# A change to a kernel

A Trainium2 kernel in raw Bass. Each change is traced through the code before it is run; then its result is given, and at the end why.

## The inputs

From the reference program:

~~~python
D_MODEL = 1024
BATCH = 1
SEQ = 128
DEPTH = 2
DEC_BATCH = 1
DEC_SEQ = 256
PAST_LEN = 128
GRID_W = 64
MOD_CHUNKS = 6
EPS = 1e-6
POOL_WIDTH = D_MODEL // 2
POOL_GROUPS = 4
POOL_GROUP_W = POOL_WIDTH // POOL_GROUPS
POOL_WINDOWS = (2, 4, 8, 16)
N_Q_HEADS = 8
N_KV_HEADS = 2
GQA_GROUP = N_Q_HEADS // N_KV_HEADS
HEAD_DIM = 64
ATTN_WIDTH = N_Q_HEADS * HEAD_DIM
KV_WIDTH = N_KV_HEADS * HEAD_DIM
WINDOW = 128
BLOCK = 128
ROPE_BASE = 10000.0
ATTN_SCALE = HEAD_DIM ** -0.5
SSD_HEADS = 16
SSD_HEADDIM = 64
SSD_INNER = SSD_HEADS * SSD_HEADDIM
SSD_GROUPS = 2
HEADS_PER_GROUP = SSD_HEADS // SSD_GROUPS
D_STATE = 128
CONV_W = 5
CHUNK = 128
CONV_CH = SSD_INNER + 2 * SSD_GROUPS * D_STATE
N_BRANCH = 3
D_FF = 4 * D_MODEL
IN_SIZES = (POOL_WIDTH, ATTN_WIDTH, KV_WIDTH, KV_WIDTH, SSD_INNER, CONV_CH, 2 * SSD_HEADS, N_BRANCH * D_MODEL)
IN_COLS = sum(IN_SIZES)
kernel_name = "hybrid_pool_swa_ssd_prefix_dit_step"
~~~

The reference program's inputs, by name, type and shape:

~~~text
x_prompt: float32 [1, 128, 1024]
x_sample: float32 [1, 256, 1024]
cache_k: float32 [1, 2, 128, 2, 64]
cache_v: float32 [1, 2, 128, 2, 64]
state_ssd: float32 [1, 2, 2, 16, 64, 128]
c: float32 [1, 1024]
c_ctx: float32 [1024]
w_mod: float32 [2, 1024, 6144]
b_mod: float32 [2, 6144]
norm1_g: float32 [2, 1024]
norm2_g: float32 [2, 1024]
w_in: float32 [2, 1024, 6944]
pool_w: float32 [2, 4, 128, 128]
pool_scale: float32 [2, 512]
w_pool_o: float32 [2, 512, 1024]
q_norm_g: float32 [2, 64]
k_norm_g: float32 [2, 64]
attn_sink: float32 [2, 8]
w_attn_o: float32 [2, 512, 1024]
conv_w: float32 [2, 5, 1536]
conv_b: float32 [2, 1536]
dt_bias: float32 [2, 2, 16]
a_log: float32 [2, 2, 16]
d_skip: float32 [2, 16]
ssd_norm_g: float32 [2, 1024]
w_ssd_o: float32 [2, 1024, 1024]
w_out: float32 [2, 1024, 1024]
w_mlp1: float32 [2, 1024, 4096]
w_mlp2: float32 [2, 4096, 1024]
~~~

## The kernel

This version passes the check below. Parts that the changes do not touch are left out, as marked.

~~~python
from contextlib import ExitStack
import numpy as np
import concourse.bass as bass
from concourse import mybir
F32 = mybir.dt.float32
F32R = mybir.dt.float32r
ALU = mybir.AluOpType
ACT = mybir.ActivationFunctionType
AX_X = mybir.AxisListType.X
P = 128
D = 1024
KT = D // P
DEPTH = 2
CTX = 128
LAT = 256
T = CTX + LAT
# ... lines 17 to 37 left out
CVW = CTX + 2 + LAT
PPW = 8 + CTX + 8 + LAT + 8
SEG = ((0, CTX), (CTX, T))
# ... lines 41 to 47 left out
    def run(l, name, n, first=0):
# ... lines 49 to 69 left out
ORDER = unit_order()
UNIT = {u: n for n, u in enumerate(ORDER)}
RAW = 8
WS = 4
STEP_ENDS, LOADS, SPLIT = [], [], []
# ... lines 75 to 81 left out
SPLIT_AT = {u: n for n, u in enumerate(SPLIT)}
def tile_banks():
    banks, used = {}, {0: None, 1: None, 2: None, 3: None}
    lru = [0, 1, 2, 3]
    def claim(tile, among=(0, 1, 2, 3)):
        b = next(x for x in lru if x in among)
        lru.remove(b)
        lru.append(b)
        banks[tile] = (b, used[b])
        used[b] = tile
# ... lines 92 to 117 left out
BANKS = tile_banks()
# ... lines 119 to 160 left out
def backbone_step(nc, consts, x_prompt, x_sample, cache_k, cache_v, state_ssd, c, c_ctx, w_mod, b_mod, norm1_g,
# ... lines 162 to 184 left out
    with ExitStack() as ctx:
        def sb(name, shape, dt=F32):
            return ctx.enter_context(nc.sbuf_tensor(name, shape, dt))
        def sb_two_types(name, name_r, shape):
            offset = (nc.sbuf_base + 31) // 32 * 32
            return sb(name, shape), nc.alloc_sbuf_tensor_at(name_r, shape, F32R, offset=offset)
        def sem(name):
            return ctx.enter_context(nc.semaphore(name))
        slots = [sb_two_types(f"raw{i}", f"wlo{i}", [P, 1024]) for i in range(RAW)]
        raw, wlo = [r[:] for r, _ in slots], [w[:] for _, w in slots]
# ... lines 195 to 204 stand in the diff
        blo += [lo[:] for _, lo in gate2_blo]
        arena_g = sb("arena_g", [P, 4 * T + KT * T])
        arena_s = sb("arena_s", [P, 7680])
        xbuf = sb("xbuf", [P, TT, INNER])
        bc_cm = sb("bc_cm", [P, 4, CVW])
        b_tm = sb("b_tm", [P, TT, 2 * P])
        cbs = sb("cbs", [P, TT, P])
        cst = sb("cst", [P, CONST_COLS])
        tri_r = sb("tri_r", [P, 2, P], F32R)
        mask_r = sb("mask_r", [P, 3, P], F32R)
        tb = sb("tb", [P, 4, 392])
        rows_a = sb("rows_a", [100, P])
        rows_b = sb("rows_b", [48, P])
        pcols = sb("pcol", [P, DEPTH, 148])
        pw = sb("pw", [P, 4, P])
        bcast = sb("bcast", [P, 216])
        kvc = sb("kvc", [P, 2, P])
        modcs = sb("modc", [P, DEPTH, 48, 2])
        coefs = sb("coef", [P, DEPTH, 2, KT, 2])
        csil = sb("csil", [P, 2, KT])
        c4 = sb("c4", [P, KT * 60])
        dts = sb("dts", [P, 14, TT * 2 * SH])
# ... lines 227 to 230 left out
        small = sb("small", [P, 112])
        bank = [ctx.enter_context(nc.psum_tensor(f"bank{i}", [P, 512], F32)) for i in range(4)]
        seg_ps = ctx.enter_context(nc.psum_tensor("seg_ps", [P, 2, 512], F32))
        y_ps = ctx.enter_context(nc.psum_tensor("y_ps", [P, 2, 512], F32))
        aux = y_ps[:, 1, :]
        ybank = y_ps[:, 0, :]
# ... lines 237 to 242 left out
        comb, eps = const("comb"), const("eps")
        tri = (upper, lower)
        qkT_at = (seg_ps[:, 0, :], seg_ps[:, 1, :], ybank, aux, seg_ps[:, 0, :])
        crow = arena_s[0:16, 0:P]
        modrow = arena_s[:, 4096 + 4 * PPW:4096 + 4 * PPW + 512]
        gate = [arena_g[:, k * T:(k + 1) * T] for k in range(4)]
        merged = arena_g[:, 4 * T:].rearrange("p (k t) -> p k t", k=KT)
# ... lines 250 to 252 left out
        ew = arena_s[:, 0:2048].rearrange("p (b h i) -> p b h i", b=2, h=HG)
        dtx = arena_s[:, 2048:3072].rearrange("p (d n) -> p d n", d=2)
        dtxd = arena_s[:, 3072:4096].rearrange("p (d n) -> p d n", d=2)
        st = arena_s[:, 4096:6144].rearrange("p (d n) -> p d n", d=4)
        stage = arena_s[:, 6144:7680].rearrange("p (d n) -> p d n", d=3)
        qT = arena_s[:, 0:1536].rearrange("p (h t) -> p h t", h=4)
        kT = arena_s[:, 1536:2560].rearrange("p (h t) -> p h t", h=2)
        prob = arena_s[:, 2560:3328].rearrange("p (h t) -> p h t", h=2)
        kdup = arena_s[:, 2560:3584].rearrange("p (n c) -> p n c", n=4)
        probT = arena_s[:, 3328:4096].rearrange("p (h t) -> p h t", h=2)
        pu = arena_s[:, 4096:4096 + 4 * PPW].rearrange("p (g t) -> p g t", g=4)
# ... lines 264 to 269 stand in the diff
            return (pcol[:, 0:60].rearrange("p (w j) -> p w j", w=CONV_W), pcol[:, 60:72], pcol[:, 72:80], pcol[:, 80:88],
                    pcol[:, 88:92], pcol[:, 92:100], pcol[:, 100:148])
        qg, kg, sink = bcast[:, 0:64], bcast[:, 64:128], bcast[:, 128:136]
        dtb, alog, dskip = bcast[:, 136:168], bcast[:, 168:200], bcast[:, 200:216]
        (dtr, dtv, dta, dte, dtw, dtl, dtm, dtd, dtf, adt, acs, eac, etot, wdec) = [dts[:, i] for i in range(14)]
        nsink, nmax, nbias, sadd, sexp = (small[:, 0:8], small[:, 8:10], small[:, 10:12], small[:, 12:14],
                                          small[:, 14:16])
# ... lines 277 to 282 stand in the diff
                                                               sem("column_loaded"))
        tri_ready, ctrans, csil_ready, c4_ready = (sem("tri_ready"), sem("ctrans"), sem("csil_ready"),
                                                              sem("c4_ready"))
# ... lines 286 to 288 left out
        modrow_ready, modcol_done, modc_ready = sem("modrow_ready"), sem("modcol_done"), sem("modc_ready")
        t_ready, h_hi, h_ready = sem("t_ready"), sem("h_hi"), sem("h_ready")
        x_wo, x_mlp = sem("x_wo"), sem("x_mlp")
# ... lines 292 to 310 left out
                                                            sem("ydiag_done"), sem("y_free"))
        state_loaded, state_staged, state_out = sem("state_loaded"), sem("state_staged"), sem("state_out")
        zs_ready, yz_ready, ysq_ready, yn_ready, ytrans, ssd_hi, ssd_ready = (sem("zs_ready"), sem("yz_ready"),
# ... lines 314 to 320 stand in the diff
        kv_out, out_staged, out_stored, ytm_done = sem("kv_out"), sem("out_staged"), sem("out_stored"), sem("ytm_done")
        dve_link, pool_link, kvd_ready, act_free = sem("dve_link"), sem("pool_link"), sem("kvd_ready"), sem("act_free")
        block = ctx.enter_context(nc.Block())
        def step_end(l, name, i, m=None):
            u = UNIT[l, name, i]
            return STEP_ENDS[u] if m is None else STEP_ENDS[u] - STEPS_OF.get(name, 2) + m + 1
        def split_end(l, name, i):
            u = UNIT[l, name, i]
            return min(len([v for v in SPLIT if v <= u]) - 1 + WS, len([v for v in SPLIT if v <= u + RAW - 2]))
        def freed(tile):
            l, name, i = tile
            if name == "kvd":
# ... lines 333 to 346 left out
                return pmix_ready, l * 4 + i + 1
            if name == "z":
                return zs_ready, l * 6 + i + 1
# ... lines 350 to 356 stand in the diff
        @block.sync
        def _(sp):
            sp.dma_start(cst[:], consts).then_inc(const_loaded, 16)
# ... lines 360 to 363 left out
            def issue(l, name, i, src, width):
                u = UNIT[l, name, i]
# ... lines 366 to 370 left out
            def wide(l, name, i, w, k0, c0):
                issue(l, name, i, w[k0:k0 + 256, c0:c0 + 512], 512)
            def tall(l, name, i, w, k0, c0):
                issue(l, name, i, w[k0:k0 + 512, c0:c0 + 256], 256)
            def mod(l, name, i):
                wide(l, name, i, w_mod_r, l * D + (i % 4) * 256, (i // 4 + (4 if name == "mod2" else 0)) * 512)
# ... lines 377 to 404 left out
            for l in range(DEPTH):
# ... lines 406 to 480 left out
                for j in range(64):
                    q, b, kh = j // 16, (j % 8) // 2, j % 2
# ... lines 483 to 488 left out
            sp.wait_ge(state_out, DEPTH * 64)
            sp.wait_ge(kv_out, DEPTH * 32)
# ... lines 491 to 495 left out
        def _(pe):
# ... lines 497 to 499 left out
            for k in range(KT):
                if k >= 4:
                    pe.wait_ge(x_mlp, k - 3)
                for t in range(TT):
                    last = nc.tensor.transpose(bank[k % 4][:, tm_cols(t)], xbuf[:, t, tm_cols(k)], ident)
                last.then_inc(xtrans, 1)
            pe.wait_ge(x_mlp, KT)
# ... lines 507 to 509 left out
            for l in range(DEPTH):
                def claim(tile):
                    b, before = BANKS[tile]
                    if before is not None:
                        signal, value = freed(before)
                        pe.wait_ge(signal, value)
                    return bank[b]
# ... lines 517 to 527 stand in the diff
                            ins = nc.tensor.matmul(dst, ul[:, k, tm_cols(m)], hi[k0 + k], start=False, stop=last and k == 3)
                        ins.then_inc(gemm_step, 1)
                def gemm_tm(name, i, cols):
                    kq = i % 4
                    uh, ul = (w.rearrange("p (k n) -> p k n", k=2)[:, :, 0:cols] for w in halves(UNIT[l, name, i]))
                    for t in range(TT):
                        tile = (l, name, 3 * (i // 4) + t)
                        dst = (claim(tile) if kq == 0 else bank[BANKS[tile][0]])[:, 0:cols]
                        for k in range(2):
                            a = 2 * kq + k
                            nc.tensor.matmul(dst, ahi[a][:, tm_cols(t)], uh[:, k, :], start=kq == 0 and k == 0, stop=False)
                            nc.tensor.matmul(dst, alo[a][:, tm_cols(t)], uh[:, k, :], start=False, stop=False)
                            ins = nc.tensor.matmul(dst, ahi[a][:, tm_cols(t)], ul[:, k, :], start=False, stop=kq == 3 and k == 1)
                        ins.then_inc(gemm_step, 1)
                def gemm_mod(of, name, i):
                    n, kq = i // 4, i % 4
                    u = UNIT[of, name, i]
# ... lines 545 to 547 left out
                    else:
                        dst = (claim((of, name, 0)) if i == 0 else bank[BANKS[of, name, 0][0]])[:]
# ... lines 550 to 567 left out
                def stats(of, norm, k_range):
                    for k in k_range:
                        pe.wait_ge(sq_ready, (of * 2 + norm) * KT + k + 1)
                        nc.tensor.matmul(ybank[:, 0:T], ones, tb[:, k % 2, 0:T], start=k == 0, stop=k == KT - 1)\
                            .then_inc(sq_used, 1)
# ... lines 573 to 585 left out
                for kq in range(4):
                    pe.wait_ge(h_ready, l * 2 * KT + 2 * kq + 2)
# ... lines 588 to 697 left out
                pe.wait_ge(modc_ready, l * 2 + 2)
# ... lines 699 to 803 left out
                for i in range(4):
                    gemm_cm("gsb", i, ahi, alo, 4 * (i % 2), i % 2 == 0, i % 2 == 1)
# ... lines 806 to 808 left out
                spare = (seg_ps[:, 0, :], seg_ps[:, 1, :], ybank, aux)
# ... lines 810 to 815 left out
                for b in range(4):
                    for kh in range(2):
                        if b == 0:
                            pe.wait_ge(ssd_ready, l * KT + 4 * kh + 4)
                        gemm_cm("so", 2 * b + kh, ahi, alo, 4 * kh, kh == 0, kh == 1)
                for b in range(4):
                    for kh in range(2):
                        if b == 0:
                            pe.wait_ge(m_ready, l * KT + 4 * kh + 4)
# ... lines 825 to 844 stand in the diff
                            gemm_cm("mlp", 16 * q + j, bhi, blo, 4 * kh, kh == 0, kh == 1)
                        if later and 16 * q + j in MOD_AT:
                            gemm_mod(l + 1, *later[MOD_AT[16 * q + j]])
                        if l + 1 < DEPTH and (q, j) == (0, 3):
                            row_transposes(l + 1)
                        if l + 1 < DEPTH and (q, j) == (1, 1):
                            mod_columns(l + 1, 0)
                        if l + 1 < DEPTH and q == 3 and j in (11, 13, 15):
                            stats(l + 1, 0, (j - 11, j - 10))
                if l + 1 < DEPTH:
                    stats(l + 1, 0, (6, 7))
            pe.wait_ge(x_mlp, (DEPTH * 4 + 1) * KT)
            for k in range(KT):
                if k >= 4:
                    pe.wait_ge(out_staged, k - 3)
                for t in range(TT):
                    ins = nc.tensor.transpose(bank[k % 4][:, tm_cols(t)], xT[:, k, tm_cols(t)], ident)
                ins.then_inc(ytm_done, 1)
        @block.scalar
        def _(act):
            act.wait_ge(const_loaded, 48)
            nc.scalar.copy(tri_r[:], cst[:, CONST["upper"][0]:CONST["lower"][1]].rearrange("p (s n) -> p s n", s=2))\
                .then_inc(tri_ready, 1)
            for n, name in enumerate(("ident", "mask1", "mask2")):
                nc.scalar.copy(mask_r[:, n, :], const(name)).then_inc(tri_ready, 1)
# ... lines 870 to 876 left out
            def weights_to(end):
                while split[0] < end:
                    n = split[0]
                    u = SPLIT[n]
                    act.wait_ge(raw_loaded[u % RAW], LOADS[u])
                    if n >= WS:
                        act.wait_ge(gemm_step, STEP_ENDS[SPLIT[n - WS]])
                    src, dst = raw[u % RAW], whi[:, n % WS, :]
                    if ORDER[u][1] == "kvd":
                        src, dst = (w.rearrange("p (k n) -> p k n", k=2)[:, :, 0:KVD_COLS] for w in (src, dst))
                    nc.scalar.copy(dst, src).then_inc(hi_ready, 1)
                    split[0] += 1
            for l in range(DEPTH):
                convw, convb, n1col, n2col, pscol, ssdcol, bmcol = columns(l)
                def ahead(name, i):
                    weights_to(split_end(l, name, i))
                def done(name, i, m=None, of=l):
                    act.wait_ge(gemm_step, step_end(of, name, i, m))
                def squares(of, norm, k):
                    if norm == 0:
                        act.wait_ge(x_mlp, of * 4 * KT + k + 1)
                    else:
                        act.wait_ge(x_wo, of * KT + k + 1)
# ... lines 900 to 912 stand in the diff
                    if of == 0 and part == 1:
                        act.wait_ge(pooled_ready, 4)
                    if of * 2 + part:
                        act.wait_ge(modcol_done, of * 2 + part)
                    src = seg_ps[:, part, :] if of else bank[BANKS[of, name, 0][0]][:]
                    nc.scalar.copy(modrow, src).then_inc(modrow_ready, 1)
# ... lines 919 to 939 stand in the diff
                for t in range(TT):
                    done("kvd", 3, t)
                    src = bank[BANKS[l, "kvd", t][0]]
                    nc.scalar.copy(qk[:, t, 512:640], src[:, 0:128])
                    nc.scalar.copy(val[:, t, :], src[:, 128:256]).then_inc(qkv_ready, 1)
                    nc.scalar.copy(dtr[:, t * 32:t * 32 + 32], src[:, 256:KVD_COLS]).then_inc(kvd_ready, 1)
                ahead("q", 3)
                for t in range(TT):
                    done("q", 3, t)
                    nc.scalar.copy(qk[:, t, 0:512], bank[BANKS[l, "q", t][0]][:]).then_inc(qkv_ready, 1)
                def conv_in(b):
                    ahead("xbc", 2 * b + 1)
                    for m in range(2):
                        j = 2 * b + m
                        done("xbc", 2 * b + 1, m)
                        if j >= 2:
                            act.wait_ge(conv_ready, l * 12 + j - 1)
                        src = bank[BANKS[l, "xbc", j][0]]
                        nc.scalar.copy(cpad[:, j % 2, 2:2 + CTX], src[:, 0:CTX])
                        nc.scalar.copy(cpad[:, j % 2, 4 + CTX:4 + T], src[:, CTX:T]).then_inc(cpad_ready, 1)
                def conv_out(b):
                    for j in (2 * b, 2 * b + 1):
                        act.wait_ge(conv_ready, l * 12 + j + 1)
                        dst = tb[:, 2 + j % 2, 0:CVW] if j < 8 else bc_cm[:, j - 8, :]
                        nc.scalar.activation(dst, tb[:, 2 + j % 2, 0:CVW], ACT.Silu).then_inc(silu_ready, 1)
                def x_copies(b):
                    for j in (2 * b, 2 * b + 1):
# ... lines 967 to 969 left out
                        nc.scalar.copy(dst, src).then_inc(xtm_ready, 1)
                act.wait_ge(pads_zeroed, (l + 1) * 6)
                for b in range(6):
# ... lines 973 to 976 left out
                    if b == 0:
                        act.wait_ge(qkss_ready, l + 1)
                        nc.scalar.activation(rsq, ssq, ACT.Sqrt, bias=eps, scale=1.0 / HD).then_inc(qkroot_ready, 1)
                for b in range(2):
                    ahead("pool", 2 * b + 1)
                    for m in range(2):
# ... lines 983 to 986 left out
                        nc.scalar.copy(pu[:, g, 16 + CTX:16 + T], src[:, CTX:T]).then_inc(pu_ready, 1)
                act.wait_ge(dt_step, l * 5 + 2)
                nc.scalar.activation(dte, dta, ACT.Exp, scale=-1.0).then_inc(dt_act, 1)
# ... lines 990 to 993 left out
                nc.scalar.copy(adt_hi[:], adt).then_inc(dt_act, 1)
# ... lines 995 to 1000 left out
                for t in range(TT):
                    act.wait_ge(qkT_done, l * 5 + t + 1)
                    nc.scalar.copy(qT[:, :, tm_cols(t)], qkT_at[t].rearrange("p (h t) -> p h t", h=4)).then_inc(qkT_ready, 1)
                for kv in range(2):
                    act.wait_ge(qkT_done, l * 5 + 4 + kv)
                    nc.scalar.copy(kT[:, kv, :], qkT_at[3 + kv]).then_inc(qkT_ready, 1)
# ... lines 1007 to 1017 left out
                def attn_round(i):
                    t, hp = i // 4, i % 4
                    act.wait_ge(pv_done, l * 12 + i + 1)
                    nc.scalar.copy(bhi[4 + hp][:, tm_cols(t)], ybank[:, 384:512]).then_inc(attn_hi, 1)
                def pool_round(g):
                    act.wait_ge(pmix_done, l * 4 + g + 1)
                    src = bank[BANKS[l, "pmix", g][0]]
                    nc.scalar.activation(bhi[g][:, :], src[:, 0:T], ACT.Copy, scale=pscol[:, g:g + 1]).then_inc(pmix_hi, 1)
# ... lines 1026 to 1053 left out
                for i in range(12):
# ... lines 1055 to 1057 left out
                    nc.scalar.copy(probT[:, :, 0:n * P], y_ps[:, :, 0:n * P]).then_inc(pT_ready, 1)
# ... lines 1059 to 1066 left out
                nc.scalar.copy(acs, aux[:, 0:96]).then_inc(acs_ready, 1)
# ... lines 1068 to 1077 left out
                def evac(g, n, dst, signal):
                    act.wait_ge(aux_done, (l * 2 + g) * 13 + n + 1)
                    nc.scalar.copy(dst, aux).then_inc(signal, 1)
# ... lines 1081 to 1108 left out
                for n in range(2):
                    ahead("z", 4 * n + 3)
                    for t in range(TT):
# ... lines 1112 to 1117 left out
                        nc.scalar.activation(dtx[:, i % 2, :], bank[BANKS[l, "z", i][0]][:], ACT.Silu).then_inc(zs_ready, 1)
                for t in range(TT):
# ... lines 1120 to 1122 left out
                    nc.scalar.activation(ew[:, t % 2].rearrange("p h i -> p (h i)"), xbuf[:, t, :], ACT.Square,
                                         accum_out=ysum[:, t:t + 1]).then_inc(ysq_ready, 1)
                ahead("gsb", 1)
                act.wait_ge(ysq_ready, (l + 1) * TT)
                nc.scalar.activation(yrs, ysum, ACT.Sqrt, bias=eps, scale=1.0 / INNER).then_inc(yroot_ready, 1)
                gate_rows("gsb", 1)
                ahead("gsb", 3)
                gate_rows("gsb", 3)
                for k in range(KT):
                    act.wait_ge(ytrans, l * KT + k + 1)
                    spare = (seg_ps[:, 0, :], seg_ps[:, 1, :], ybank, aux)[k % 4]
                    nc.scalar.activation(ahi[k][:, :], spare[:, 0:T], ACT.Copy, scale=ssdcol[:, k:k + 1]).then_inc(ssd_hi, 1)
                for b in range(4):
                    ahead("so", 2 * b + 1)
# ... lines 1137 to 1150 stand in the diff
                    for b in range(4):
                        ahead("mlp", 16 * q + 2 * b + 1)
# ... lines 1153 to 1165 stand in the diff
                        ahead("mlp", 16 * q + 8 + 2 * b + 1)
                        if l + 1 < DEPTH and q == 3:
                            squares(l + 1, 0, 2 * b)
                            squares(l + 1, 0, 2 * b + 1)
            for k in range(KT):
                act.wait_ge(ytm_done, k + 1)
                nc.scalar.copy(xbuf[:, :, tm_cols(k)], bank[k % 4][:, 0:T].rearrange("p (t n) -> p t n", t=TT))\
                    .then_inc(out_staged, 1)
        @block.vector
        def _(dve):
            nc.vector.memset(c4[:], 0.0).then_inc(c4_ready, 1)
            for k in range(KT):
                dve.wait_ge(xtrans, k + 1)
                nc.vector.tensor_copy(xT[:, k, :], bank[k % 4][:, 0:T]).then_inc(x_mlp, 1)
            split, linked = [0], [0]
            def link(ins):
                linked[0] += 1
                ins.then_inc(dve_link, 1)
                dve.wait_ge(dve_link, linked[0])
            def weights_to(end):
                while split[0] < end:
                    n = split[0]
                    u = SPLIT[n]
                    dve.wait_ge(hi_ready, n + 1)
                    full, top, rest = raw[u % RAW], whi[:, n % WS, :], wlo[u % RAW]
                    if ORDER[u][1] == "kvd":
                        full, top, rest = (w.rearrange("p (k n) -> p k n", k=2)[:, :, 0:KVD_COLS] for w in (full, top, rest))
                    nc.vector.tensor_tensor(rest, full, top.bitcast(F32), ALU.subtract).then_inc(lo_ready, 1)
                    split[0] += 1
            for l in range(DEPTH):
                convw, convb, n1col, n2col, pscol, ssdcol, bmcol = columns(l)
                modc, coef = modcs[:, l], coefs[:, l]
                def ahead(name, i):
# ... lines 1199 to 1226 stand in the diff
                    n, at = ((4, 384), (8, 416))[part]
                    dve.wait_ge(modcol_done, of * 2 + part + 1)
                    if part == 0:
                        dve.wait_ge(pcol_ready, of + 1)
                    nc.vector.tensor_tensor(modcs[:, of, a:b, :].rearrange("p (n j) v -> p n j v", j=4),
                                            aux[:, at:at + 8 * n].rearrange("p (j n v) -> p n j v", j=4, v=2),
                                            bm[:, a:b].rearrange("p (n j) -> p n j", j=4).unsqueeze(3)
                                            .to_broadcast([P, n, 4, 2]), ALU.add)\
                        .then_inc(modc_ready, 1)
                    dve.wait_ge(modc_ready, of * 2 + part + 1)
                    gain = (n1, n2)[part]
                    s = (8, 32)[part]
                    link(nc.vector.scalar_tensor_tensor(coefs[:, of, part], modcs[:, of, s:s + 8, :], 1.0,
# ... lines 1240 to 1246 stand in the diff
                for a, b in ((0, 2), (2 + CTX, 4 + CTX), (4 + T, 6 + T)):
                    nc.vector.memset(cpad[:, :, a:b], 0.0).then_inc(pads_zeroed, 1)
                for a, b in ((0, 8), (8 + CTX, 16 + CTX), (16 + T, 24 + T)):
                    nc.vector.memset(pu[:, :, a:b], 0.0).then_inc(pads_zeroed, 1)
                dve.wait_ge(param_loaded, (l + 1) * 9 * 16)
                link(nc.vector.tensor_scalar(nsink, sink, -1.0, None, ALU.mult))
                if l:
                    modulation(l, 1)
                ahead("kvd", 3)
                ahead("q", 3)
                def conv(b):
                    ahead("xbc", 2 * b + 1)
                    for j in (2 * b, 2 * b + 1):
# ... lines 1260 to 1264 left out
                        row, src = tb[:, 2 + j % 2, 0:CVW], cpad[:, j % 2, :]
                        link(nc.vector.tensor_scalar(row, src[:, 0:CVW], convw[:, 0, j:j + 1], convb[:, j:j + 1], ALU.mult, ALU.add))
                        for w in range(1, CONV_W):
                            ins = nc.vector.scalar_tensor_tensor(row, src[:, w:w + CVW], convw[:, w, j:j + 1], row, ALU.mult, ALU.add)
# ... lines 1269 to 1271 left out
                def qk_norm():
                    dve.wait_ge(qksq_ready, l + 1)
                    heads = [P, TT, NQK, HD]
                    nc.vector.tensor_reduce(ssq, rtmp.rearrange("p t (h d) -> p t h d", d=HD), AX_X, ALU.add).then_inc(qkss_ready, 1)
# ... lines 1276 to 1281 left out
                    for t in range(TT):
                        nc.vector.tensor_tensor(qkh[:, t, 0:8], qkh[:, t, 0:8], qg.unsqueeze(1).to_broadcast([P, 8, HD]), ALU.mult)
                        ins = nc.vector.tensor_tensor(qkh[:, t, 8:10], qkh[:, t, 8:10], kg.unsqueeze(1).to_broadcast([P, 2, HD]),
# ... lines 1285 to 1287 left out
                def qk_rope():
                    qkh = qk.rearrange("p t (h d) -> p t h d", d=HD)
                    rt = rtmp.rearrange("p t (h d) -> p t h d", d=HD)
                    for t in (1, 2):
                        link(nc.vector.tensor_tensor(rt[:, 0], qkh[:, t], rope[:, t - 1, 0:1, :].to_broadcast([P, NQK, HD]), ALU.mult))
                        dve.wait_ge(qkrot_half, l * 4 + 2 * t)
                        ins = nc.vector.tensor_tensor(qkh[:, t], rt[:, 0], rt[:, t], ALU.add)
# ... lines 1295 to 1297 left out
                def softplus():
                    by_t = lambda v: v.rearrange("p (t h) -> p t h", t=TT)
                    wide = lambda v: v.unsqueeze(1).to_broadcast([P, TT, 2 * SH])
                    nc.vector.tensor_tensor(by_t(dtv), by_t(dtr), wide(dtb), ALU.add).then_inc(dt_step, 1)
                    dve.wait_ge(dt_step, l * 5 + 1)
                    nc.vector.scalar_tensor_tensor(dta, dtv, -1.0, dtv, ALU.mult, ALU.max).then_inc(dt_step, 1)
                    dve.wait_ge(dt_act, l * 4 + 1)
                    nc.vector.tensor_scalar(dtw, dte, 1.0, None, ALU.add).then_inc(dt_step, 1)
# ... lines 1306 to 1313 left out
                    nc.vector.scalar_tensor_tensor(dta, dtv, 0.0, dtl, ALU.max, ALU.add).then_inc(dt_step, 1)
# ... lines 1315 to 1320 left out
                    nc.vector.tensor_scalar(nadt_lo[:], adt_lo[:].bitcast(F32), -1.0, None, ALU.mult).then_inc(adt_ready, 1)
# ... lines 1322 to 1330 left out
                def head_max(i):
# ... lines 1332 to 1338 left out
                    nc.vector.tensor_tensor(sadd, nbias, sink[:, 2 * hp:2 * hp + 2], ALU.add).then_inc(sadd_ready, 1)
# ... lines 1340 to 1347 left out
                def attn_rest(i):
                    t, hp = i // 4, i % 4
                    dve.wait_ge(attn_hi, l * 12 + i + 1)
                    nc.vector.tensor_tensor(blo[4 + hp][:, tm_cols(t)], ybank[:, 384:512], bhi[4 + hp][:, tm_cols(t)].bitcast(F32),
                                            ALU.subtract).then_inc(attn_ready, 1)
                def pooled(g):
                    dve.wait_ge(pwin_ready, l * 4 + g + 1)
                    a, b = 8, 16 + T
                    nc.vector.scalar_tensor_tensor(pu[:, g, a:b], pwin[:, g % 2, a:b], 1.0 / WINDOWS[g], pu[:, g, a:b],
                                                   ALU.mult, ALU.subtract).then_inc(pooled_ready, 1)
                def pool_rest(g):
                    dve.wait_ge(pmix_hi, l * 4 + g + 1)
                    nc.vector.scalar_tensor_tensor(blo[g][:, :], bank[BANKS[l, "pmix", g][0]][:, 0:T], pscol[:, g:g + 1],
                                                   bhi[g][:, :].bitcast(F32), ALU.mult, ALU.subtract).then_inc(pmix_ready, 1)
# ... lines 1362 to 1400 left out
                nc.vector.tensor_tensor(dtm, aux[:, 96:192], acs, ALU.subtract).then_inc(rem_ready, 1)
                dve.wait_ge(decay_ready, l + 1)
                nc.vector.tensor_tensor(wdec, wdec, dta, ALU.mult).then_inc(wdec_ready, 1)
                def weigh(g, i):
                    t, e = i // 2, i % 2
                    dve.wait_ge(exp_ready, (l * 2 + g) * 6 + i + 1)
                    nc.vector.scalar_tensor_tensor(ew[:, e], ew[:, e], 1.0, cbs[:, t, :].unsqueeze(1).to_broadcast([P, HG, P]),
                                                   ALU.min, ALU.mult).then_inc(w_ready, 1)
# ... lines 1409 to 1413 left out
                def next_state(g, n, t, e, src, dst):
# ... lines 1415 to 1417 left out
                    nc.vector.tensor_tensor(st[:, dst, :], st[:, dst, :], aux, ALU.add).then_inc(aux_free, 1)
                def y_diag(g, t):
                    cols = slice(g * 512, g * 512 + 512)
                    dve.wait_ge(xd_ready, (l * 2 + g) * 3 + t + 1)
                    dve.wait_ge(ydiag_done, (l * 2 + g) * 6 + 2 * t + 2)
                    nc.vector.tensor_tensor(xbuf[:, t, cols], xbuf[:, t, cols], ybank, ALU.add).then_inc(y_free, 1)
                    dve.wait_ge(y_free, (l * 2 + g) * 3 + t + 1)
                def y_off(g, n, t, e):
                    cols = slice(g * 512, g * 512 + 512)
                    dve.wait_ge(aux_done, (l * 2 + g) * 13 + n + 1)
                    nc.vector.tensor_tensor(heads(ytmp), heads(aux), per_head(eac, t, e, g), ALU.mult).then_inc(aux_free, 1)
                    dve.wait_ge(aux_free, (l * 2 + g) * 13 + n + 1)
                    link(nc.vector.tensor_tensor(xbuf[:, t, cols], xbuf[:, t, cols], ytmp, ALU.add))
                for g in range(2):
# ... lines 1432 to 1434 left out
                    nc.vector.tensor_copy(cbs[:].rearrange("p t n -> p (t n)"), aux[:, 0:T]).then_inc(aux_free, 1)
# ... lines 1436 to 1464 left out
                for n in range(2):
                    ahead("z", 4 * n + 3)
                    for t in range(TT):
                        cols = slice(n * 512, n * 512 + 512)
# ... lines 1469 to 1474 left out
                for t in range(TT):
                    nc.vector.tensor_scalar(xbuf[:, t, :], xbuf[:, t, :], yrs[:, t:t + 1], None, ALU.mult).then_inc(yn_ready, 1)
                ahead("gsb", 3)
                for k in range(KT):
                    dve.wait_ge(ssd_hi, l * KT + k + 1)
                    spare = (seg_ps[:, 0, :], seg_ps[:, 1, :], ybank, aux)[k % 4]
                    nc.vector.scalar_tensor_tensor(alo[k][:, :], spare[:, 0:T], ssdcol[:, k:k + 1], ahi[k][:, :].bitcast(F32),
                                                   ALU.mult, ALU.subtract).then_inc(ssd_ready, 1)
                for b in range(4):
                    ahead("so", 2 * b + 1)
                    for m in range(2):
                        k = 2 * b + m
                        done("so", 2 * b + 1, m)
                        gated(k, 16 + k, (l, "so", k), mtmp, (gate if k < 4 else gate2)[k % 4])
                        dve.wait_ge(gated_ready, l * 24 + 16 + k + 1)
                        nc.vector.tensor_tensor(merged[:, k, :], merged[:, k, :], mtmp, ALU.add).then_inc(merged_full, 1)
                        dve.wait_ge(m_hi, l * KT + k + 1)
                        nc.vector.scalar_tensor_tensor(blo[k][:, :], merged[:, k, :], 0.5, bhi[k][:, :].bitcast(F32), ALU.mult,
                                                       ALU.subtract).then_inc(m_ready, 1)
                def add_to_x(k, gain, psum, signal):
                    for v, (a, b) in enumerate(SEG):
                        ins = nc.vector.scalar_tensor_tensor(xT[:, k, a:b], psum[:, a:b], modc[:, gain + k, v:v + 1], xT[:, k, a:b],
                                                             ALU.mult, ALU.add)
                    ins.then_inc(signal, 1)
                for b in range(4):
                    ahead("wo", 2 * b + 1)
                    for m in range(2):
# ... lines 1502 to 1522 stand in the diff
                            k = 2 * b + m
                            done("mlp", 16 * q + 8 + 2 * b + 1, m)
                            add_to_x(k, 40, bank[BANKS[l, "mlp", 16 * q + 8 + k][0]], x_mlp)
        @block.gpsimd
        def _(pool):
            pool_links = [0]
            def link(ins):
                pool_links[0] += 1
                ins.then_inc(pool_link, 1)
                pool.wait_ge(pool_link, pool_links[0])
            for l in range(DEPTH):
                pool.wait_ge(qkv_ready, (l + 1) * 6)
                nc.gpsimd.tensor_tensor(rtmp, qk, qk, ALU.mult).then_inc(qksq_ready, 1)
# ... lines 1536 to 1545 left out
                for g in range(4):
# ... lines 1547 to 1551 left out
                    lo, hi, shift = 1, PPW, 1
                    for level in range(1, g + 1):
                        lo, hi = lo + shift, hi - shift
# ... lines 1555 to 1558 left out
                    for a, b in ((8, 8 + CTX), (16 + CTX, 16 + T)):
                        ends = s[:, a:b].rearrange("p (e i) -> p e i", i=8)[:, ::(b - a) // 8 - 1, :]
                        ins = nc.gpsimd.tensor_tensor(ends, ends, edge[:, g], ALU.mult)
# ... lines 1562 to 1613 left out
~~~

## The check

Each version is built for the chip and then run in the instruction-level simulator with its race detector on. The run must end, and the outputs must be finite and agree with the reference within bounds. A version can fail by a data race, a semaphore race, a deadlock, NaN or inf, wrong values, a read of memory that it has not written, or a refusal by the build. The simulator fills memory that was never written with NaN and refuses most reads of bytes that still belong to an earlier tile.

## Change 1, to the kernel above

~~~diff
--- before.py
+++ after.py
@@ -195,10 +195,11 @@
         whi = sb("whi", [P, WS, 1024], F32R)
         xT = sb("xT", [P, KT, T])
         def rows_of(name):
-            t = sb(name, [P, KT, T], F32R)
-            return [t[:, k, :] for k in range(KT)]
-        ahi, alo = rows_of("ahi"), rows_of("alo")
-        bhi = rows_of("bhi")
+            t = sb(name, [P, KT, T + 2], F32R)
+            return t, [t[:, k, 0:T] for k in range(KT)]
+        (ahi_all, ahi), (alo_all, alo) = rows_of("ahi"), rows_of("alo")
+        bhi_all = sb("bhi", [P, KT, T], F32R)
+        bhi = [bhi_all[:, k, :] for k in range(KT)]
         blo = [sb(f"blo{k}", [P, T], F32R)[:] for k in range(4)]
         gate2_blo = [sb_two_types(f"gate2_{k}", f"blo{k}", [P, T]) for k in range(4, 8)]
         gate2 = [g[:] for g, _ in gate2_blo]
@@ -264,6 +265,7 @@
         pwin = arena_s[:, 4096 + 4 * PPW:4096 + 6 * PPW].rearrange("p (g t) -> p g t", g=2)
         cpad = arena_s[:, 6544:6544 + 2 * CPW].rearrange("p (j t) -> p j t", j=2)
         mtmp = tb[:, 2, 0:T]
+        rstd2 = arena_s[:, 0:T]
         ytmp = tb[:].rearrange("p a b -> p (a b)")[:, 0:512]
         def columns(l):
             pcol = pcols[:, l, :]
@@ -277,6 +279,7 @@
         den, rden, ysum, yrs = small[:, 16:18], small[:, 18:20], small[:, 20:23], small[:, 24:27]
         ssq = small[:, 32:62]
         rsq = small[:, 64:94]
+        hbias = small[:, 96:100].rearrange("p (n v) -> p n v", v=2)
         raw_loaded = [sem(f"raw_loaded{i}") for i in range(RAW)]
         hi_ready, lo_ready, gemm_step = sem("hi_ready"), sem("lo_ready"), sem("gemm_step")
         const_loaded, x_loaded, param_loaded, column_loaded = (sem("const_loaded"), sem("x_loaded"), sem("param_loaded"),
@@ -314,7 +317,8 @@
                           sem("ysq_ready"), sem("yn_ready"), sem("ytrans"), sem("ssd_hi"), sem("ssd_ready"))
         gate_ready, gated_ready, merged_step, merged_full, m_hi, m_ready = (sem("gate_ready"), sem("gated_ready"),
                           sem("merged_step"), sem("merged_full"), sem("m_hi"), sem("m_ready"))
-        relu_ready, hid_hi, hid_ready = sem("relu_ready"), sem("hid_hi"), sem("hid_ready")
+        scaled_ready, relu_ready, hid_hi, hid_ready = sem("scaled_ready"), sem("relu_ready"), sem("hid_hi"), sem("hid_ready")
+        shift_hi = sem("shift_hi")
         root_ready, qkss_ready, qkroot_ready, yroot_ready = (sem("root_ready"), sem("qkss_ready"), sem("qkroot_ready"),
                                                              sem("yroot_ready"))
         hid_sq, kdup_ready, pwin_ready = sem("hid_sq"), sem("kdup_ready"), sem("pwin_ready")
@@ -350,7 +354,7 @@
             if name == "wo":
                 return x_wo, l * KT + i + 1
             q, k = i // 16, i % 16
-            return (relu_ready, (l * 4 + q) * KT + k + 1) if k < 8 else (x_mlp, (l * 4 + q) * KT + k + 1)
+            return (scaled_ready, (l * 4 + q) * KT + k + 1) if k < 8 else (x_mlp, (l * 4 + q) * KT + k + 1)
         def tm_cols(i):
             return slice(i * P, (i + 1) * P)
         CV = ((0, P), (CTX + 2, CTX + 2 + P), (CTX + 2 + P, CVW))
@@ -517,11 +521,11 @@
                 def halves(u):
                     pe.wait_ge(lo_ready, SPLIT_AT[u] + 1)
                     return whi[:, SPLIT_AT[u] % WS, :], wlo[u % RAW]
-                def gemm_cm(name, i, hi, lo, k0, first, last):
+                def gemm_cm(name, i, hi, lo, k0, first, last, cols=T):
                     uh, ul = (w.rearrange("p (k n) -> p k n", k=4) for w in halves(UNIT[l, name, i]))
                     for m in range(2):
                         tile = (l, name, 2 * i + m if first and last else i - i % 2 + m)
-                        dst = (claim(tile) if first else bank[BANKS[tile][0]])[:, 0:T]
+                        dst = (claim(tile) if first else bank[BANKS[tile][0]])[:, 0:cols]
                         for k in range(4):
                             nc.tensor.matmul(dst, uh[:, k, tm_cols(m)], hi[k0 + k], start=first and k == 0, stop=False)
                             nc.tensor.matmul(dst, uh[:, k, tm_cols(m)], lo[k0 + k], start=False, stop=False)
@@ -825,20 +829,22 @@
                         gemm_cm("wo", 2 * b + kh, bhi, blo, 4 * kh, kh == 0, kh == 1)
                     if b >= 1:
                         stats(l, 1, (2 * b - 2, 2 * b - 1))
-                stats(l, 1, (6, 7))
                 later = []
                 if l + 1 < DEPTH:
                     later = [("mod1", i) for i in range(16)] + [("mod2", i) for i in range(32 - MOD_LATE)]
                     for name, i in later[0:MOD_LATE]:
                         gemm_mod(l + 1, name, i)
                     later = later[MOD_LATE:]
+                hx, lx = ([t[:, k, :] for k in range(KT)] for t in (ahi_all, alo_all))
                 for q in range(4):
                     for j in range(16):
                         kh = j % 2
                         if j < 8:
                             if j < 2 and q == 0:
                                 pe.wait_ge(h_ready, l * 2 * KT + KT + 4 * kh + 4)
-                            gemm_cm("mlp", 16 * q + j, ahi, alo, 4 * kh, kh == 0, kh == 1)
+                            gemm_cm("mlp", 16 * q + j, hx, lx, 4 * kh, kh == 0, kh == 1, T + 2)
+                            if j == 0 and q == 0:
+                                stats(l, 1, (6, 7))
                         else:
                             if j < 10:
                                 pe.wait_ge(hid_ready, (l * 4 + q) * KT + 4 * kh + 4)
@@ -900,13 +906,17 @@
                     if k >= 2:
                         act.wait_ge(sq_used, (of * 2 + norm) * KT + k - 1)
                     nc.scalar.activation(tb[:, k % 2, 0:T], xT[:, k, :], ACT.Square).then_inc(sq_ready, 1)
-                def h_rows(norm, k_range):
+                def h_rows(k_range):
                     for k in k_range:
-                        act.wait_ge(t_ready, (l * 2 + norm) * KT + k + 1)
+                        act.wait_ge(t_ready, l * KT + k + 1)
                         for v, (a, b) in enumerate(SEG):
                             ins = nc.scalar.activation(ahi[k][:, a:b], tb[:, 2 + k % 2, a:b], ACT.Identity,
-                                                       bias=modcs[:, l, 24 * norm + k, v:v + 1], scale=coefs[:, l, norm, k, v:v + 1])
+                                                       bias=modcs[:, l, k, v:v + 1], scale=coefs[:, l, 0, k, v:v + 1])
                         ins.then_inc(h_hi, 1)
+                def scaled_hi(k):
+                    for v, (a, b) in enumerate(SEG):
+                        ins = nc.scalar.activation(ahi[k][:, a:b], xT[:, k, a:b], ACT.Copy, scale=coefs[:, l, 1, k, v:v + 1])
+                    ins.then_inc(h_hi, 1)
                 def mod_rows(of, part):
                     name = ("mod1", "mod2")[part]
                     done(name, (15, 31)[part], of=of)
@@ -919,21 +929,21 @@
                 def column_copy(of):
                     act.wait_ge(ptrans, of + 1)
                     nc.scalar.copy(pcols[:, of, :], aux[:, 0:148]).then_inc(pcol_ready, 1)
-                def root(norm):
+                def root(norm, dst):
                     act.wait_ge(sq_used, (l * 2 + norm + 1) * KT)
-                    nc.scalar.activation(tb[:, 0, 0:T], ybank[:, 0:T], ACT.Sqrt, bias=eps, scale=1.0 / D).then_inc(root_ready, 1)
+                    nc.scalar.activation(dst, ybank[:, 0:T], ACT.Sqrt, bias=eps, scale=1.0 / D).then_inc(root_ready, 1)
                 if l == 0:
                     squares(0, 0, 0)
                     squares(0, 0, 1)
                     column_copy(0)
                     for k in range(2, KT):
                         squares(0, 0, k)
-                root(0)
+                root(0, tb[:, 0, 0:T])
                 if l == 0:
                     mod_rows(0, 0)
                 for kq in range(4):
                     weights_to(SPLIT_AT[UNIT[l, "kvd", kq]] + 1)
-                    h_rows(0, (2 * kq, 2 * kq + 1))
+                    h_rows((2 * kq, 2 * kq + 1))
                 if l:
                     mod_rows(l, 1)
                 ahead("kvd", 3)
@@ -1137,14 +1147,15 @@
                     for m in range(2):
                         act.wait_ge(merged_full, l * KT + 2 * b + m + 1)
                         nc.scalar.activation(bhi[2 * b + m][:, :], merged[:, 2 * b + m, :], ACT.Copy, scale=0.5).then_inc(m_hi, 1)
+                act.wait_ge(modc_ready, l * 2 + 2)
+                nc.scalar.copy(ahi_all[:, :, T:T + 2], modcs[:, l, 24:32, :]).then_inc(shift_hi, 1)
                 for b in range(4):
                     ahead("wo", 2 * b + 1)
                     for m in range(2):
                         squares(l, 1, 2 * b + m)
-                root(1)
-                for j in range(4):
-                    h_rows(1, (2 * j, 2 * j + 1))
-                    weights_to(SPLIT_AT[UNIT[l, "mlp", j]] + 1)
+                        scaled_hi(2 * b + m)
+                ahead("mlp", 0)
+                root(1, rstd2)
                 for q in range(4):
                     if l + 1 < DEPTH and q == 1:
                         mod_rows(l + 1, 0)
@@ -1153,13 +1164,15 @@
                         for m in range(2):
                             k = 2 * b + m
                             n = (l * 4 + q) * KT + k
-                            done("mlp", 16 * q + 2 * b + 1, m)
+                            act.wait_ge(scaled_ready, n + 1)
                             if n >= 2:
-                                act.wait_ge(hid_ready, n - 1)
-                            nc.scalar.activation(tb[:, k % 2, 0:T], bank[BANKS[l, "mlp", 16 * q + k][0]][:, 0:T], ACT.Relu)\
-                                .then_inc(relu_ready, 1)
+                                act.wait_ge(hid_sq, n - 1)
+                            row = tb[:, 2 + k % 2, 0:T]
+                            for v, (c, d) in enumerate(SEG):
+                                ins = nc.scalar.activation(row[:, c:d], tb[:, k % 2, c:d], ACT.Relu, bias=hbias[:, k % 2, v:v + 1])
+                            ins.then_inc(relu_ready, 1)
                             act.wait_ge(relu_ready, n + 1)
-                            nc.scalar.activation(bhi[k][:, :], tb[:, k % 2, 0:T], ACT.Square).then_inc(hid_hi, 1)
+                            nc.scalar.activation(bhi[k][:, :], row, ACT.Square).then_inc(hid_hi, 1)
                         if l + 1 < DEPTH and q == 0 and b == 2:
                             column_copy(l + 1)
                     for b in range(4):
@@ -1199,28 +1212,34 @@
                     weights_to(split_end(l, name, i))
                 def done(name, i, m=None):
                     dve.wait_ge(gemm_step, step_end(l, name, i, m))
-                def norm_rows(norm, name):
+                def norm_rows():
                     rstd = tb[:, 0, 0:T]
-                    dve.wait_ge(root_ready, l * 2 + norm + 1)
+                    dve.wait_ge(root_ready, l * 2 + 1)
                     link(nc.vector.reciprocal(rstd, rstd))
                     def scaled(k):
                         nc.vector.tensor_tensor(tb[:, 2 + k % 2, 0:T], xT[:, k, :], rstd, ALU.mult).then_inc(t_ready, 1)
                     scaled(0)
                     scaled(1)
                     for k in range(KT):
-                        dve.wait_ge(h_hi, (l * 2 + norm) * KT + k + 1)
+                        dve.wait_ge(h_hi, l * 2 * KT + k + 1)
                         row = tb[:, 2 + k % 2, :]
                         for v, (a, b) in enumerate(SEG):
-                            ins = nc.vector.tensor_scalar(row[:, a:b], row[:, a:b], coef[:, norm, k, v:v + 1],
-                                                          modc[:, 24 * norm + k, v:v + 1], ALU.mult, ALU.add)
+                            ins = nc.vector.tensor_scalar(row[:, a:b], row[:, a:b], coef[:, 0, k, v:v + 1], modc[:, k, v:v + 1],
+                                                          ALU.mult, ALU.add)
                         link(ins)
                         nc.vector.tensor_tensor(alo[k][:, :], row[:, 0:T], ahi[k][:, :].bitcast(F32), ALU.subtract)\
                             .then_inc(h_ready, 1)
                         if k + 2 < KT:
-                            dve.wait_ge(h_ready, (l * 2 + norm) * KT + k + 1)
+                            dve.wait_ge(h_ready, l * 2 * KT + k + 1)
                             scaled(k + 2)
                         if k % 2:
-                            weights_to(SPLIT_AT[UNIT[l, name, k // 2]] + 1)
+                            weights_to(SPLIT_AT[UNIT[l, "kvd", k // 2]] + 1)
+                def scaled_lo(k):
+                    dve.wait_ge(h_hi, (l * 2 + 1) * KT + k + 1)
+                    for v, (a, b) in enumerate(SEG):
+                        ins = nc.vector.scalar_tensor_tensor(alo[k][:, a:b], xT[:, k, a:b], coef[:, 1, k, v:v + 1],
+                                                             ahi[k][:, a:b].bitcast(F32), ALU.mult, ALU.subtract)
+                    ins.then_inc(h_ready, 1)
                 def modulation(of, part):
                     n1, n2, bm = columns(of)[2], columns(of)[3], columns(of)[6]
                     a, b = ((0, 16), (16, 48))[part]
@@ -1240,7 +1259,7 @@
                                                         gain.unsqueeze(2).to_broadcast([P, KT, 2]), ALU.add, ALU.mult))
                 if l == 0:
                     modulation(0, 0)
-                norm_rows(0, "kvd")
+                norm_rows()
                 if l:
                     dve.wait_ge(ssd_ready, l * KT)
                     dve.wait_ge(state_out, l * 64)
@@ -1502,21 +1521,36 @@
                         k = 2 * b + m
                         done("wo", 2 * b + 1, m)
                         add_to_x(k, 16, bank[BANKS[l, "wo", k][0]], x_wo)
-                norm_rows(1, "mlp")
+                    if b == 0:
+                        dve.wait_ge(shift_hi, l + 1)
+                        nc.vector.tensor_tensor(alo_all[:, :, T:T + 2], modc[:, 24:32, :], ahi_all[:, :, T:T + 2].bitcast(F32),
+                                                ALU.subtract)
+                    dve.wait_ge(x_wo, l * KT + 2 * b + 2)
+                    scaled_lo(2 * b)
+                    scaled_lo(2 * b + 1)
+                ahead("mlp", 0)
+                dve.wait_ge(root_ready, l * 2 + 2)
+                link(nc.vector.reciprocal(rstd2, rstd2))
                 for q in range(4):
                     for b in range(4):
                         ahead("mlp", 16 * q + 2 * b + 1)
+                        n = (l * 4 + q) * KT + 2 * b
+                        for m in range(2):
+                            psum = bank[BANKS[l, "mlp", 16 * q + 2 * b + m][0]]
+                            done("mlp", 16 * q + 2 * b + 1, m)
+                            if n:
+                                dve.wait_ge(hid_ready, n + m - 1)
+                            nc.vector.tensor_copy(hbias[:, m, :], psum[:, T:T + 2])
+                            nc.vector.tensor_tensor(tb[:, m, 0:T], psum[:, 0:T], rstd2, ALU.mult).then_inc(scaled_ready, 1)
                         for m in range(2):
                             k = 2 * b + m
-                            n = (l * 4 + q) * KT + k
-                            row = tb[:, 2 + k % 2, 0:T]
-                            dve.wait_ge(relu_ready, n + 1)
-                            nc.vector.tensor_tensor(row, tb[:, k % 2, 0:T], tb[:, k % 2, 0:T], ALU.mult).then_inc(hid_sq, 1)
-                            dve.wait_ge(hid_sq, n + 1)
-                            dve.wait_ge(hid_hi, n + 1)
-                            nc.vector.tensor_tensor(blo[k][:, :], row, bhi[k][:, :].bitcast(F32), ALU.subtract).then_inc(hid_ready, 1)
-                        if l + 1 < DEPTH and q == 1 and b == 1:
-                            modulation(l + 1, 0)
+                            row = tb[:, 2 + m, 0:T]
+                            dve.wait_ge(relu_ready, n + m + 1)
+                            nc.vector.tensor_tensor(tb[:, m, 0:T], row, row, ALU.mult).then_inc(hid_sq, 1)
+                            dve.wait_ge(hid_sq, n + m + 1)
+                            dve.wait_ge(hid_hi, n + m + 1)
+                            nc.vector.tensor_tensor(blo[k][:, :], tb[:, m, 0:T], bhi[k][:, :].bitcast(F32), ALU.subtract)\
+                                .then_inc(hid_ready, 1)
                     for b in range(4):
                         ahead("mlp", 16 * q + 8 + 2 * b + 1)
                         for m in range(2):
~~~

### Trace

1. The hunks in order.
- `rows_of`: `ahi`, `alo` widen to T+2 = 386 columns, with `ahi_all`, `alo_all` as whole tensors; `bhi` keeps T.
- New views `rstd2` = `arena_s[:, 0:T]` and `hbias` = `small[:, 96:100]`.
- New semaphores `scaled_ready`, `shift_hi`. `freed` for mlp up-tiles now names `scaled_ready`.
- PE: `gemm_cm` gains `cols`; the up-projection reads `hx`, `lx` at 386 columns; `stats(l, 1, (6, 7))` moves behind the first mlp unit.
- ACT: `h_rows` serves norm 0 only; `scaled_hi`, the shift copy, `root(norm, dst)`, and a Relu with bias into `tb[:, 2 + k % 2]` are new.
- DVE: `norm_rows` serves norm 0 only; `scaled_lo`, the shift remainder and the `rstd2` multiply on PSUM are new. The pair `if l + 1 < DEPTH and q == 1 and b == 1:` / `modulation(l + 1, 0)` goes out.

2. Widened matmul: does 386 columns fit? 386 * 4 = 1544 bytes, under one 2 KiB bank, so the Trainium skill's one-bank rule holds. `hx[k]` is `t[:, k, :]`, 386 wide, equal to dst `0:cols`. The other callers keep T with the `0:T` views. SBUF grows by 2 * 8 * 2 * 4 = 128 bytes per partition; the total cannot be formed from the print.

3. Who writes columns T:T+2 before PE reads them? ACT: `nc.scalar.copy(ahi_all[:, :, T:T + 2], modcs[:, l, 24:32, :]).then_inc(shift_hi, 1)` after `modc_ready >= l*2+2`. DVE at b == 0 waits `shift_hi >= l+1` and writes the `alo_all` columns, then runs `scaled_lo(0)`, which increments `h_ready`. PE waits `h_ready >= l*16 + 8 + 4`. For l = 0 this rests on modulation (0,0) and (0,1) having run; the call for (0,1) stands in lines left out.

4. Does the moved `stats` make a cycle at l = 0? ACT: `squares(6)` waits `sq_used >= 8+5 = 13`, given by PE's stats (4,5) in wo b = 3. `squares(7)` waits 14, given by the same call. `ahead("mlp", 0)` comes before `root`, so PE has mlp unit 0's weights. PE then runs unit 0 once `h_ready` is 12, and stats 6, 7 bring `sq_used` to 16. `root(1)` waits 16. DVE's `ahead("mlp", 0)` needs only `hi_ready`, which ACT gives before `root`. No cycle.

5. Is `rstd2` safe in `arena_s[:, 0:384]`? It overlays `ew`, `qT` and `crow`. The last `ew` use is ACT's Square with `ysq_ready`, before so and wo. ACT writes `rstd2` after that, and DVE inverts it after `root_ready >= l*2+2` with a `link`. The next layer's `qT` copy waits `qkT_done`, which lies behind all mlp work through `x_mlp`. The bytes are not shared in time.

6. Hidden rows, trips n = 0, 1, a middle one, the last. n = 0: DVE copies `hbias`, multiplies into `tb[:, 0]`, `scaled_ready` 1; m = 1 waits `hid_ready >= 0`. ACT waits `scaled_ready >= 1`, writes `tb[:, 2]`, squares into `bhi[0]`. DVE squares into `tb[:, 0]`, subtracts, `hid_ready` 1. For n = 2, m = 0 DVE waits `hid_ready >= 1`, so row 0 is finished before `tb[:, 0]` is overwritten; ACT waits `hid_sq >= 1` before rewriting `tb[:, 2]`. A middle trip, n = 10, m = 0, waits 9; the last, n = 62, m = 1, waits 62. The relu to square step in place of `tb[:, m]` follows `relu_ready >= n+m+1`, after ACT has read it. `freed` at `scaled_ready` is right: both PSUM reads precede that increment on DVE's queue.

7. The counters. `h_hi` and `h_ready` get 8 from norm 0 and 8 from norm 1 per layer, matching `l*2*KT` and `(l*2+1)*KT`. `t_ready` now gets 8 per layer, matching `l * KT + k + 1`. `root_ready` gets two per layer.

8. The removed pair: who now produces layer 1's first modulation? The old call at l = 0, q = 1, b = 1 was `modulation(1, 0)`: it wrote `modcs[:, 1, 0:16]`, raised `modc_ready` to 3, and wrote `coefs[:, 1, 0]`. In the new text the remaining printed calls are `if l == 0: modulation(0, 0)` and `if l: modulation(l, 1)`. The left-out lines are unchanged and the old printed call already supplied this step once, so no other call replaces it. PE's `mod_columns(1, 0)` still puts the sums in `aux`, and no instruction carries them on.

9. The first consumer. At l = 1, DVE skips `modulation(0, 0)`, enters `norm_rows`, waits `root_ready >= 3`, and `scaled(0)` raises `t_ready` to 9. ACT `h_rows((0, 1))` waits `t_ready >= 9` and runs `nc.scalar.activation(ahi[k][:, a:b], ..., bias=modcs[:, l, k, v:v + 1], scale=coefs[:, l, 0, k, v:v + 1])` with l = 1. No wait on `modc_ready` stands there, so it does not stall; the scale and bias bytes have had no writer. They hold the NaN fill. DVE's `tensor_scalar` with `coef[:, 0, k, v:v + 1]` reads the same unwritten bytes after `h_hi`.

10. What follows, were the run to go on? DVE reaches `modulation(1, 1)`: its add raises `modc_ready` from 2 to 3, then `dve.wait_ge(modc_ready, of * 2 + part + 1)` wants 4. Only three increments exist, so DVE would wait for ever, and PE's `modc_ready >= l*2+2` = 4 could not be met either. That is a certain hang, but `norm_rows()` comes before `if l: modulation(l, 1)` on DVE's queue, so the unwritten read comes earlier on every schedule.

11. Weighing. The widened rows, the moved stats and the hidden loop hold. The lost `modulation(l + 1, 0)` leaves `coefs[:, 1, 0]` and `modcs[:, 1, 0:16]` without a writer; ACT's first `h_rows` of layer 1 is expected to read them, before the missing `modc_ready` increment can hang the run. NaN spreading and the hang are later faces of the same loss. The forecast is a read of memory never written.

Verdict before the run: it reads memory that it has not written, or goes out of bounds (chance of passing: 3 in 100).

### Result

The version read memory that it had not written, or went out of bounds.

~~~text
RuntimeError: Attempt to read data for sbuf tensor modc (id: 55) accessed memory that's uninitialized
~~~

## Trying a fix

Steps 8 and 9 found this fault: the message's `modc` is the tensor behind `modcs`, and its uninitialized bytes are layer 1's first-part columns, left without a writer by the removed pair. The repair must restore `modulation(l + 1, 0)` at q = 1, b = 1.

~~~diff
--- before.py
+++ after.py
@@ -1552,4 +1552,6 @@
                             nc.vector.tensor_tensor(blo[k][:, :], tb[:, m, 0:T], bhi[k][:, :].bitcast(F32), ALU.subtract)\
                                 .then_inc(hid_ready, 1)
+                        if l + 1 < DEPTH and q == 1 and b == 1:
+                            modulation(l + 1, 0)
                     for b in range(4):
                         ahead("mlp", 16 * q + 8 + 2 * b + 1)
~~~

The call writes `modcs[:, 1, 0:16]` and `coefs[:, 1, 0]` and raises `modc_ready` to 3, so part 1 can later reach 4. PE sends `modcol_done` 3 after unit j = 1 of q = 1, before the units of b = 1, so the wait closes no cycle. The remaining risk is a second fault in the new hidden loop, or a left-out use of `small[:, 96:100]`; the printed waits there hold, so a pass is likely. Chance of passing: 87 in 100.

The patched version passed the check.

The run confirms that the returned call was all this version lacked for the check; it was not run on a chip. The patch cures the fault: it restores the writer and the `modc_ready` increment, adds no wait beyond the call's own, and gives up no part of the change. The run does not prove each hunk alone, the hidden loop or `hbias` included.

## Why change 1 failed

Bytes that an activation takes as scale or bias must be written before they are read, as the message shows for `modc`. Before the change `modulation(l + 1, 0)` stood earlier on DVE's queue than the `scaled(k)` calls that raise `t_ready`, so ACT's wait on `t_ready` covered the coefficients too.

Not run: without the simulator's check, the scale and bias would be whatever those bytes hold, and by the code the run would then stop as step 10 says.

The trace in hindsight. Step 8, the search for another `modulation(1, 0)`, decided it, and step 9 found the first reader with the right counts (`t_ready` 9, `root_ready` 3).

Step 6 is false in "m = 1 waits `hid_ready >= 0`": `if n:` guards that wait, and with n = 0 nothing is waited for. Its other values (1, 9, 62) recount correctly, and nothing hangs on it.

Step 3 rested on left-out lines for `modulation(0, 1)`, and step 8 on their not holding another call. The message and the passing repair bear out the second. The run of the patched version also met no fault in the widened rows, the moved `stats` or the `rstd2` overlay of steps 2 to 6. The hang of step 10 was never reached; the patched version, with the fourth increment restored, does not have it.

To carry over. When a loop body is rewritten, list every call the old body made for a later layer or stage, such as `modulation(l + 1, 0)`, and find in the new text who writes those buffers and raises that semaphore before their first reader.
